# A change to a kernel

A Trainium2 kernel in raw Bass. Each change is traced through the code before it is run; then its result is given, and at the end why.

## The inputs

From the reference program:

~~~python
D_MODEL = 2048
BATCH = 1
SEQ = 256
DEPTH = 1
MIX_WIDTH = D_MODEL
ATTN_WIDTH = MIX_WIDTH // 2
REC_WIDTH = MIX_WIDTH - ATTN_WIDTH
N_ATTN_HEADS = 8
V_HEAD_DIM = ATTN_WIDTH // N_ATTN_HEADS
QK_NOPE_DIM = 128
QK_ROPE_DIM = 64
QK_HEAD_DIM = QK_NOPE_DIM + QK_ROPE_DIM
Q_LORA_RANK = 512
KV_LORA_RANK = 256
ROPE_THETA = 10000.0
Q_BLOCK = 128
N_REC_HEADS = 8
REC_HEAD_DIM = REC_WIDTH // N_REC_HEADS
CONV_WIDTH = 4
LRU_C = 8.0
N_PEER_HEADS = 8
PEER_TOPK = 16
N_KEYS = 128
N_EXPERTS = N_KEYS * N_KEYS
PEER_QUERY_DIM = 256
PEER_HALF = PEER_QUERY_DIM // 2
TOKEN_CHUNK = 128
EPS = 1e-6
OFF_CQ = 0
OFF_CKV = OFF_CQ + Q_LORA_RANK
OFF_KR = OFF_CKV + KV_LORA_RANK
OFF_XR = OFF_KR + QK_ROPE_DIM
OFF_YG = OFF_XR + REC_WIDTH
IN_COLS = OFF_YG + REC_WIDTH
DEPTH_2 = 2
GRID_W = 64
CTX_LEN = 256
D_MLSTM = D_MODEL // 2
N_MLSTM_HEADS = 4
MLSTM_HEAD_DIM = D_MLSTM // N_MLSTM_HEADS
MLSTM_CHUNK = 64
QK_CONV = 3
N_DIR = 2
D_POOL = D_MODEL - D_MLSTM
D_SGU = D_MODEL
def setup_inputs(seed=0):
    out = dict(first_inputs(seed))
    for name, value in second_inputs(seed + 1).items():
        if name != "x":
            out[name + "_2"] = value
    return out
def setup_inputs(seed=0):
    import zlib
    import numpy as np
    out = dict(_drawn_inputs(seed))
    spreads = {}
    factors = {'b_rgate': 4.877,
     'b_igate': 2.826,
     'ffn_norm_g': 7.313,
     'ctx_2': 8.0,
     'c_ctx_2': 6.251,
     'ada_b_2': 5.298,
     'conv_qk_2': 54.424,
     'b_igate_2': 64.0,
     'b_fgate_2': 3.56,
     'mh_norm_g_2': 8.0,
     'pool_scale_2': 8.0,
     'sgu_ln_g_2': 8.0,
     'sgu_ln_b_2': 45.24,
     'b_sp_2': 7.182}
    for name, (base, spread) in spreads.items():
        noise = np.random.default_rng([zlib.crc32(name.encode()), seed]).standard_normal(out[name].shape)
        drawn = base * np.exp(spread * noise) if base else spread * noise
        out[name] = __import__('jax').numpy.asarray(drawn.astype(out[name].dtype))
    for name, factor in factors.items():
        out[name] = (out[name] * factor).astype(out[name].dtype)
    return out
~~~

## The kernel

This version passes the check below. Parts that the changes do not touch are left out, as marked.

~~~python
from contextlib import ExitStack
import numpy as np
import concourse.bass as bass
from concourse import mybir
F32 = mybir.dt.float32
F32R = mybir.dt.float32r
I32 = mybir.dt.int32
U32 = mybir.dt.uint32
ALU = mybir.AluOpType
ACT = mybir.ActivationFunctionType
AX = mybir.AxisListType
P = 128
D = 2048
S = 256
TT = S // P
KD = D // P
EPS, LN_EPS = 1e-6, 1e-5
NH, DN, DR = 8, 128, 64
DQ = DN + DR
ATT = REC = 1024
QL, KVL = 512, 256
RG_C = 8.0
PH, PK, NKEY = 8, 16, 128
MH, MD = 4, 256
GRID_W = 64
POOL_WINDOWS = (2, 4, 8, 16)
PG = 256
SH = 8
ALPHA = 4.0 ** 0.25
NEG = -1.0e30
RING = 4
PIECES = 4
BANKS = 8
ROWS = 10
N_ADA = 3 * D // 512
ROW_LIST = [("u", 0, j) for j in range(P)]
ROW_LIST += [("u", 1, _j) for _j in range(P)]
ROW_LIST += [("v", _tt, _j) for _tt in range(TT) for _j in range(P)]
ROW_AT = {row: n for n, row in enumerate(ROW_LIST)}
FIRST_ROWS, FIRST_PLACES = 18, 6
def row_slot(n):
    return n % FIRST_PLACES if n < FIRST_ROWS else (n - FIRST_ROWS + FIRST_PLACES) % ROWS
ADA_ORDER = tuple(range(24))
ADA_START = (0,)
ADA_ATT = {2 * n - 1: n for n in range(1, 9)}
ADA_OUT = (9, 10)
ADA_PEER = (11, 12, 13, 14)
ADA_POST = (22, 23)
LAT = (("l_q", 0), ("l_q", 1), ("l_k", 0), ("l_k", 1), ("l_g", 0), ("l_v", 0), ("l_v", 1), ("l_u", 0), ("l_u", 1),
       ("l_o", 0), ("l_o", 1), ("l_zp", 0), ("l_zp", 1), ("l_z", 0), ("l_z", 1))
LAT_ADA = {("l_q", 0): 15, ("l_k", 0): 16, ("l_v", 0): 17, ("l_u", 0): 18, ("l_o", 0): 19, ("l_zp", 0): 20,
           ("l_z", 0): 21}
LAT_HEAD = {("l_u", 1): 0, ("l_o", 0): 1, ("l_o", 1): 2, ("l_zp", 0): 3}
LO_POOL = ("l_u", "l_o", "l_zp", "l_z")
COLS = {}
_at = 0
for _name, _n in (("mix_g", 16), ("q_g", 4), ("kv_g", 2), ("attn_g", 8), ("rec_g", 8), ("conv_w", 32),
                  ("conv_b", 8), ("b_rg", 8), ("b_ig", 8), ("lam", 8), ("conv_qk", 48), ("ada_b", 96),
                  ("b_sp", 8), ("cond", 32), ("b_i", 1), ("b_f", 1)):
    COLS[_name] = (_at, _n)
    _at += _n
NCOLS = _at
CONSTS = {}
_at = 0
for _name, _n in (("ident", 128), ("upto", 128), ("zeros", 128), ("from", 128), ("ones", 128), ("iota", 16),
                  ("freq", 32), ("sum4", 2)):
    CONSTS[_name] = (_at, _n)
    _at += _n
NCONSTS = _at
class Plan:
    def __init__(self):
        self.unit, self.slot, self.release, self.loads = {}, {}, [], []
        self.used = self.piece_used = 0
        self.lo = {"dve": 0, "pool": 0}
        self.piece, self.piece_release, self.piece_lo = {}, [], []
    def units(self, name, n):
        for i in range(n):
            self.unit[name, i] = len(self.unit)
    def gemm(self, name, chunks, slots, units, width):
        for c in range(chunks):
            for i in range(units):
                self.unit[name, c * units + i] = len(self.unit)
            for s in range(slots):
                self.slot[name, c, s] = len(self.loads)
                self.loads.append((name, c, s, width))
                if s < slots - 1:
                    self.used += 1
                    self.release.append(("used", self.used))
                else:
                    self.release.append(("unit", self.unit[name, (c + 1) * units - 1]))
# ... lines 91 to 107 left out
    def split_gemm(self, name, chunks, units):
        for c in range(chunks):
            self.split_chunk(name, c, units)
    def turn(self, c):
        self.unit["adaT", c] = len(self.unit)
    def ada(self, chunks):
        for n, c in enumerate(chunks):
            self.gemm(("ada", c), 1, 4, 1, 2048)
            if n:
                self.unit["adaT", chunks[n - 1]] = len(self.unit)
        if chunks:
            self.unit["adaT", chunks[-1]] = len(self.unit)
    def mlstm(self, h):
        for name in ("mb", "ms"):
            for i in (2 * h, 2 * h + 1):
                self.unit[name, i] = len(self.unit)
def make_plan():
    p = Plan()
    p.ada(ADA_START)
    p.units("xT", 8)
    p.gemm("in_q", 1, 4, 2, 2048)
# ... lines 129 to 136 left out
    p.units("qkT", 16)
    for step in range(2 * NH + 2):
        for name, lag in (("score", 0), ("probT", 1), ("pv", 2)):
            if 0 <= step - lag < 2 * NH:
                p.unit[name, step - lag] = len(p.unit)
        if step in ADA_ATT:
            p.ada((ADA_ATT[step],))
    p.units("rec_ss", 1)
    p.units("attT", 4)
    p.gemm("w_out", 4, 4, 2, 2048)
    p.ada(ADA_OUT)
    p.units("fT", 8)
    for c in range(4):
        p.gemm(("pq", c), 1, 4, 4, 2048)
        p.units(("psc", c), TT)
    p.ada(ADA_PEER)
    p.gemm("c_k", 2, 4, 4, 2048)
    p.gemm("c_g", 1, 1, 1, 256)
    p.gemm("c_v", 2, 4, 2, 2048)
    p.units("x2T", 8)
    for step in LAT:
        name, c = step
        if step in LAT_ADA:
            p.gemm(("ada", LAT_ADA[step]), 1, 4, 1, 2048)
        if name == "l_g":
            p.gemm("l_g", 1, 1, 1, 256)
        else:
            p.split_chunk(name, c, 4 if name in ("l_q", "l_k") else 2)
        if step in LAT_ADA:
            p.turn(LAT_ADA[step])
        if step == ("l_u", 0):
            p.units("gT", 1)
            p.mlstm(0)
        if step in LAT_HEAD:
            h = LAT_HEAD[step]
            for i in range(4):
                p.unit["mn", 4 * h + i] = len(p.unit)
            if h + 1 < MH:
                p.mlstm(h + 1)
        if step == ("l_zp", 1):
            p.units("rT", 4)
            p.units("yp", 4)
        if step == ("l_z", 0):
            for i in range(4):
                p.unit["yT", i] = len(p.unit)
# ... lines 182 to 184 left out
    p.split_gemm("w_even", 4, 2)
    p.ada(ADA_POST)
    p.units("x3T", 8)
    p.split_gemm("odd", 12, 2)
# ... lines 189 to 193 left out
def build(nc, t, out):
    plan = make_plan()
    ctx = ExitStack()
    with ctx:
        def sb(name, n, dt=F32):
            return ctx.enter_context(nc.sbuf_tensor(name, [P, n], dt))
        sems = {}
        def sem(name):
            if name not in sems:
                sems[name] = ctx.enter_context(nc.semaphore(name))
            return sems[name]
# ... lines 205 to 207 left out
        X = sb("X", TT * D)
        HT = sb("HT", KD * S)
        XN = sb("XN", TT * D)
        W = sb("W", 22336)
        base = ring_base + 4 * (RING + PIECES) * 2048
        assert nc.sbuf_base == base + 4 * (3 * 4096 + 22336)
        def over(name, words):
            return nc.alloc_sbuf_tensor_at(name, [P, KD * S], F32R, offset=base + 4 * words)\
                .ap().rearrange("p (k s) -> p k s", k=KD)
        HI = over("hi", 4096)
        LO_EVEN = over("lo_even", 12288)
        HI_Y = over("hi_y", 12288 + 16392)
        LO_Y = over("lo_y", 12288 + 10248)
        LO_ODD = over("lo_odd", 8192)
        GATE_W = nc.alloc_sbuf_tensor_at("gate_w", [P, 512], F32R, offset=base + 4 * (12288 + 10248)).ap()
        col = sb("col", NCOLS)
        cst = sb("cst", NCONSTS)
        ada = sb("ada", 2 * 48 * 2)
        stat = sb("stat", 288)
        pos = sb("pos", TT, I32)
        psum = ctx.enter_context(nc.psum_tensor("psum", [P, BANKS * 512], F32))
        def w(at, n):
            return W[:, at:at + n]
        heads_g = w(21144, 2 * DQ)
        trig = w(21568, 2 * TT * 32)
        def column(name, i=0):
            at = COLS[name][0] + i
            return col[:, at:at + 1]
        def column8(name):
            return col[:, COLS[name][0]:COLS[name][0] + 8]
        def const(name, lo=0, hi=None):
            at, n = CONSTS[name]
            return cst[:, at + lo:at + (n if hi is None else hi)]
        def st(at, n=1):
            return stat[:, at:at + n]
        IDENT = const("ident")
        ONES = const("ones")
        CAUSAL = cst[:, CONSTS["zeros"][0]:CONSTS["zeros"][0] + 256]
        FWD_MASK = cst[:, CONSTS["upto"][0]:CONSTS["upto"][0] + 256]
        BWD_MASK = CAUSAL
# ... lines 248 to 252 left out
        XR = w(0, 2072).rearrange("p (j s) -> p j s", j=8)
        GA = w(0, 2048)
        XC = w(2072, 2048)
        xc3 = XC.rearrange("p (j s) -> p j s", j=8)
        RR = w(4120, 2048)
        II = w(6168, 2048)
        YG = w(8216, 2048)
        WG = w(10264, 2048).rearrange("p (g h n) -> p g h n", g=2, h=8)
        TMP = w(10264, 2048)
        CQ = w(12312, 1024).rearrange("p (t n) -> p t n", t=TT)
        CKR = w(13336, 640).rearrange("p (t n) -> p t n", t=TT)
        CQT = w(13976, 1024).rearrange("p (k s) -> p k s", k=4)
        CKVT = w(15000, 512).rearrange("p (k s) -> p k s", k=2)
        QR = w(15512, 3072).rearrange("p (t n) -> p t n", t=TT)
        qr4 = w(15512, 3072).rearrange("p (t h n) -> p t h n", t=TT, h=NH)
        KV = X[:, :].rearrange("p (t n) -> p t n", t=TT)
        kv4 = X[:, :].rearrange("p (t h n) -> p t h n", t=TT, h=NH)
        kr4 = w(18584, 1024).rearrange("p (t h n) -> p t h n", t=TT, h=NH)
        SQ = w(19608, 1536)
        AO = w(12312, 2048).rearrange("p (t n) -> p t n", t=TT)
        SC = w(19608, 512).rearrange("p (b n) -> p b n", b=2)
        PR = w(20120, 512).rearrange("p (b n) -> p b n", b=2)
        PT = w(20632, 512).rearrange("p (b n) -> p b n", b=2)
        MIX = w(15512, 4096).rearrange("p (k s) -> p k s", k=KD)
        QT = HT[:, 0:2048].rearrange("p (h s) -> p h s", h=NH)
        KT = HT[:, 2048:4096].rearrange("p (h s) -> p h s", h=NH)
        QRT = XN[0:DR, 0:2048].rearrange("p (h s) -> p h s", h=NH)
        KRT = XN[0:DR, 2048:4096].rearrange("p (h s) -> p h s", h=NH)
        PQ = w(0, 4096).rearrange("p (k s) -> p k s", k=KD)
        KEYS = w(4096, 2048).rearrange("p (k n) -> p k n", k=KD)
        SS = w(6144, 4096).rearrange("p (t k n) -> p t k n", t=TT, k=16)
        GF = w(10240, 2048)
# ... lines 285 to 287 left out
        TOP = w(10432, 32).rearrange("p (h n) -> p h n", h=2)
        POS = w(10464, 32).bitcast(U32).rearrange("p (h n) -> p h n", h=2)
        HALF_I = w(10496, 64).bitcast(U32)
        HALF_F = w(10560, 64)
        PICK = w(10624, 64)
        CAND = w(10752, 512)
        cand4 = CAND.rearrange("p (h a b) -> p h a b", h=2, a=PK)
        cand3 = CAND.rearrange("p (h c) -> p h c", h=2)
        HOT = w(11264, 1024)
        EARLY_ROWS = nc.alloc_sbuf_tensor_at("early_rows", [P, PIECES * 2048], F32,
                                             offset=ring_base + 4 * RING * 2048).ap()
        ROW = [w(14336, 2048), w(12288, 2048)]
# ... lines 300 to 308 left out
        def row_place(n):
            slot = row_slot(n)
            return ROW[slot], sem(f"row_full{slot}"), 16 * slot_turn[n]
        def row_taken(eng, n):
            eng.wait_ge(sem("row_used"), n + 1)
        EIDX = w(21568, 256).bitcast(I32)
        PGATE = w(21824, 256)
        PACT = w(22080, 256)
        KC2 = w(16392, 2048).rearrange("p (j s) -> p j s", j=8)
        VC = w(18440, 2056).rearrange("p (t h n) -> p t h n", t=TT, h=MH)
        LIF = w(20496, 1024).rearrange("p (g s) -> p g s", g=2)
        QL2 = w(4096, 2048).rearrange("p (j s) -> p j s", j=8)
        KL2 = w(6144, 2048).rearrange("p (j s) -> p j s", j=8)
        VL = w(8192, 2056).rearrange("p (t h n) -> p t h n", t=TT, h=MH)
        DEC = [w(10248, 1024).rearrange("p (k s) -> p k s", k=4),
               w(11272, 1024).rearrange("p (k s) -> p k s", k=4)]
        GROWS = w(12296, 2048).rearrange("p (g s) -> p g s", g=4)
        ZP = w(12296, 2048).rearrange("p (t n) -> p t n", t=TT)
        OG = w(14344, 2048).rearrange("p (t n) -> p t n", t=TT)
        ZT = [w(14344 + 1024 * c, 1024).rearrange("p (t n) -> p t n", t=TT) for c in range(2)]
        UP = XN[:, 0:2048].rearrange("p (t n) -> p t n", t=TT)
        HM = XN[:, 2048:4096].rearrange("p (t n) -> p t n", t=TT)
        POOLW = w(4096, 2048).rearrange("p (k n) -> p k n", k=8)
        RT = w(6144, 2048).rearrange("p (k s) -> p k s", k=8)
        PSC = w(8192, 1024)
        MHG = w(9216, 1024)
        WHOLE_Y = w(4096, 2048).rearrange("p (b n) -> p b n", b=4)
        GBC = w(0, 2048)
        LNB = w(2048, 2048)
        LNG = w(6144, 2048)
        WHOLE = w(8192, 2048).rearrange("p (b n) -> p b n", b=4)
# ... lines 340 to 342 left out
        SLG = w(12288, 2048)
        SLB = w(14336, 2048)
        WSP = w(16384, 1024).rearrange("p (h n) -> p h n", h=SH)
        GBC1 = w(4096, 2048)
        LNG1 = w(17408, 2048)
        LNB1 = w(19456, 2048)
        ada_v = ada[:, :].rearrange("p (l k c) -> p l k c", l=2, k=48)
        POOLC = w(21568, 512)
        cond_s = sb("cond_s", 64)
        ADAROW = sb("adarow", 512)[:, :]
        def bank(key):
            b = plan.unit[key] % BANKS
            return psum[:, 512 * b:512 * b + 512]
        def wait_unit(eng, key):
            u = plan.unit[key]
            eng.wait_ge(sem(f"bank_full{u % BANKS}"), u // BANKS + 1)
        def give(ins, key):
            u = plan.unit[key]
            ins.then_inc(sem(f"bank_free{u % BANKS}"), 1)
        def gave(eng, key):
            u = plan.unit[key]
            eng.wait_ge(sem(f"bank_free{u % BANKS}"), u // BANKS + 1)
        def chain(eng, name):
            count = [0]
            def seq(ins):
                count[0] += 1
                ins.then_inc(sem(name), 1)
                eng.wait_ge(sem(name), count[0])
            return seq
# ... lines 372 to 396 left out
        def _(pool):
            nc.gpsimd.memset(cond_s[:, 32:64], 0.0).then_inc(sem("cond_zero"), 1)
            nc.gpsimd.memset(XR[:, :, 0:3], 0.0).then_inc(sem("padded"), 1)
            for n, (table, tt, j) in enumerate(ROW_LIST):
                if table == "u" and j % 32 == 0:
                    pool.wait_ge(sem(f"idx_ready{tt}"), j // 32 + 1)
                if slot_before[n] is not None:
                    row_taken(pool, slot_before[n])
                elif row_slot(n) == 6:
# ... lines 406 to 416 left out
            def whole_lo(name, hi, lo, whole, units):
                for i in units:
                    n = i // 2
                    pool.wait_ge(sem(name + "_act"), n + 1)
                    nc.gpsimd.tensor_tensor(lo[:, 2 * i:2 * i + 2, :],
                                            whole[:, n % 2, :].rearrange("p (a s) -> p a s", a=2),
                                            hi[:, 2 * i:2 * i + 2, :], ALU.subtract).then_inc(sem(name + "_pool"), 1)
            whole_lo("x2T", HI, LO_EVEN, WHOLE, range(0, 8, 2))
            for name, c in LAT:
                if name in LO_POOL:
                    for j in range(8):
# ... lines 428 to 438 left out
        def _(pe):
            def open_unit(key):
                u = plan.unit[key]
                if u >= BANKS:
                    pe.wait_ge(sem(f"bank_free{u % BANKS}"), u // BANKS)
                return bank(key)
            def close(ins, key):
                ins.then_inc(sem(f"bank_full{plan.unit[key] % BANKS}"), 1)
            def slot_of(name, c, s):
                n = plan.slot[name, c, s]
                pe.wait_ge(sem(f"slot_full{n % RING}"), 16 * (n // RING + 1))
                return ring[:, 2048 * (n % RING):2048 * (n % RING) + 2048]
# ... lines 451 to 465 left out
            def feature_gemm(name, chunks, rhs):
                for c in range(chunks):
                    o = [open_unit((name, 4 * c + m4)) for m4 in range(4)]
                    for s in range(4):
                        sl = slot_of(name, c, s)
                        for kk in range(4):
                            k = 4 * s + kk
                            for m4 in range(4):
                                m = nc.tensor.matmul(o[m4][:, 0:S], sl[:, kk * 512 + m4 * P:kk * 512 + m4 * P + P],
                                                     rhs[:, k, :], start=(k == 0), stop=(k == KD - 1))
                                if k == KD - 1:
                                    close(m, (name, 4 * c + m4))
                        if s < 3:
                            m.then_inc(sem("slot_used"), 1)
            def split_chunk(name, c, hi, lo, features, later=None):
                n_units = 4 if features else 2
                o = [open_unit((name, n_units * c + i)) for i in range(n_units)]
                for j in range(8):
                    n = plan.piece[name, c, j]
                    eng, count = plan.piece_lo[n]
                    pe.wait_ge(sem("lo_" + eng), count)
                    if j == 4 and later is not None:
                        wait_split(later, 4)
                    pc = split[:, 2048 * (n % PIECES):2048 * (n % PIECES) + 2048]
                    for kk in range(2):
                        k = 2 * j + kk
                        whi, wlo = pc[:, 512 * kk:512 * kk + 512], pc[:, 1024 + 512 * kk:1536 + 512 * kk]
                        for i in range(n_units):
# ... lines 494 to 500 left out
                            for b, (lhs, rhs) in enumerate(terms):
                                m = nc.tensor.matmul(dst, lhs, rhs, start=(k == 0 and b == 0),
                                                     stop=(k == KD - 1 and b == 2))
                            if k == KD - 1:
                                close(m, (name, n_units * c + i))
                    if j < 7:
                        m.then_inc(sem("piece_used"), 1)
            def split_gemm(name, chunks, lo):
                for c in range(chunks):
                    split_chunk(name, c, HI, lo, False)
            def ada_chunk(c):
                name = ("ada", c)
                if c == 0:
                    pe.wait_ge(sem("cond_ready"), 1)
# ... lines 515 to 523 left out
            def ada_turn(c):
                pe.wait_ge(sem("adarow_ready"), ADA_ORDER.index(c) + 1)
                o = open_unit(("adaT", c))
                for a in range(4):
                    m = nc.tensor.matmul(o[:, 2 * a:2 * a + 2], ADAROW[:, a * P:(a + 1) * P], const("sum4"),
                                         start=True, stop=True)
                close(m, ("adaT", c))
            def ada_group(chunks):
                for n, c in enumerate(chunks):
                    ada_chunk(c)
                    if n:
                        ada_turn(chunks[n - 1])
                if chunks:
                    ada_turn(chunks[-1])
            def gate_gemm(name, rhs):
                sl = slot_of(name, 0, 0)
                o = open_unit((name, 0))
                for g in range(2):
                    for k in range(KD):
                        m = nc.tensor.matmul(o[0:8, g * S:g * S + S], sl[:, k * 16 + 8 * g:k * 16 + 8 * g + 8],
                                             rhs[:, k, :], start=(k == 0), stop=(k == KD - 1))
                close(m, (name, 0))
            def split_gates(name, lo):
                pe.wait_ge(sem("gate_w_lo"), 1)
                o = open_unit((name, 0))
                for g in range(2):
                    for k in range(KD):
                        a = k * 16 + 8 * g
                        for b, (wt, x_) in enumerate(((GATE_W[:, a:a + 8], HI), (GATE_W[:, a:a + 8], lo),
                                                      (GATE_W[:, 256 + a:264 + a], HI))):
                            m = nc.tensor.matmul(o[0:8, g * S:g * S + S], wt, x_[:, k, :],
                                                 start=(k == 0 and b == 0), stop=(k == KD - 1 and b == 2))
                close(m, (name, 0))
            def transposes(name, tiles, src, first=0):
                for i in range(first, tiles // 2):
                    o = open_unit((name, i))
                    for kk in range(2):
                        for tt in range(TT):
                            m = nc.tensor.transpose(o[:, kk * S + tt * P:kk * S + (tt + 1) * P],
                                                    src(2 * i + kk, tt), IDENT)
                    close(m, (name, i))
            def wait_split(name, n=4):
                pe.wait_ge(sem(name + "_act"), n)
                pe.wait_ge(sem(name + "_pool"), n)
                pe.wait_ge(sem(name + "_dve"), n)
            def wait_T(name):
                pe.wait_ge(sem(name + "_act"), 4)
                pe.wait_ge(sem(name + "_dve"), 4)
            pe.wait_ge(sem("const_loaded"), 16)
            ada_group(ADA_START)
            pe.wait_ge(sem("xn_ready"), TT)
            transposes("xT", KD, lambda k, tt: xn3[:, tt, k * P:(k + 1) * P])
# ... lines 576 to 604 left out
            for step in range(2 * NH + 2):
# ... lines 606 to 629 left out
                if step in ADA_ATT:
                    ada_group((ADA_ATT[step],))
            pe.wait_ge(sem("rec_sq"), 1)
            o = open_unit(("rec_ss", 0))
# ... lines 634 to 640 left out
            token_gemm("w_out", 4, MIX)
            ada_group(ADA_OUT)
            pe.wait_ge(sem("fn_ready"), TT)
            transposes("fT", KD, lambda k, tt: xn3[:, tt, k * P:(k + 1) * P])
            wait_T("fT")
            pe.wait_ge(sem("keys_loaded"), 16)
            for c in range(4):
                feature_gemm(("pq", c), 1, ht)
                pe.wait_ge(sem("pq_ready"), 4 * c + 4)
                for tt in range(TT):
                    o = open_unit((("psc", c), tt))
                    for a in range(4):
                        k = 4 * c + a
                        m = nc.tensor.matmul(o[:, a * P:(a + 1) * P], PQ[:, k, tt * P:(tt + 1) * P], KEYS[:, k, :],
                                             start=True, stop=True)
                    close(m, (("psc", c), tt))
            ada_group(ADA_PEER)
            pe.wait_ge(sem("ctx_ready"), KD)
            feature_gemm("c_k", 2, ht)
            gate_gemm("c_g", ht)
            token_gemm("c_v", 2, ht)
            pe.wait_ge(sem("xlat_ready"), TT)
            transposes("x2T", KD, lambda k, tt: x3[:, tt, k * P:(k + 1) * P])
            ada_chunk(LAT_ADA[LAT[0]])
            wait_split("x2T")
            def latent_chunk(name, c):
                ada = LAT_ADA.get((name, c))
                if ada is not None and (name, c) != LAT[0]:
                    ada_chunk(ada)
                if name == "l_g":
                    split_gates("l_g", LO_EVEN)
                else:
                    split_chunk(name, c, HI, LO_EVEN, name in ("l_q", "l_k"))
                if ada is not None:
                    ada_turn(ada)
            def m_scores(h):
                for n in (2 * h, 2 * h + 1):
# ... lines 678 to 689 left out
            def m_head(h):
                for d in range(2):
                    pe.wait_ge(sem("prob2_ready"), 2 * h + d + 1)
                    for tt in range(TT):
                        key = ("mn", 4 * h + 2 * d + tt)
                        o = open_unit(key)
                        tiles = [0, 1] + ([2, 3] if (tt == 1) == (d == 0) else [2 + tt])
                        for n, kt in enumerate(tiles):
                            v = VC[:, kt, h, :] if kt < 2 else VL[:, kt - 2, h, :]
                            m = nc.tensor.matmul(o[:, 0:MD + 1], DEC[d][:, kt, tt * P:(tt + 1) * P], v,
                                                 start=(n == 0), stop=(n == len(tiles) - 1))
                        close(m, key)
            def gate_rows(name, layer):
                for i in range(4):
                    o = open_unit((name, i))
                    for a in range(4):
                        k = 32 + 4 * i + a
                        m = nc.tensor.matmul(o[:, a * P:(a + 1) * P],
                                             ada_v[:, layer, k, 0:1].to_broadcast([P, P]), IDENT,
                                             start=True, stop=True)
                    close(m, (name, i))
            y_src = lambda k, tt: UP[:, tt, k * P:(k + 1) * P] if k < 8 else HM[:, tt, (k - 8) * P:(k - 7) * P]
            for name, c in LAT[:8]:
                latent_chunk(name, c)
            pe.wait_ge(sem("rows_ready"), 1)
# ... lines 715 to 725 left out
            m_scores(0)
            for name, c in LAT[8:12]:
                latent_chunk(name, c)
                h = LAT_HEAD[name, c]
                m_head(h)
                if h + 1 < MH:
                    m_scores(h + 1)
            latent_chunk("l_zp", 1)
            pe.wait_ge(sem("poolc_loaded"), 16)
            pe.wait_ge(sem("up_ready"), 1)
# ... lines 736 to 745 left out
            for i in range(4):
                tt, pair = i // 2, i % 2
                o = open_unit(("yp", i))
                for a in range(2):
                    g = 2 * pair + a
                    for dd in range(2):
                        m = nc.tensor.matmul(o[:, a * PG:(a + 1) * PG], RT[:, 2 * g + dd, tt * P:(tt + 1) * P],
                                             POOLW[:, 2 * g + dd, :], start=(dd == 0), stop=(dd == 1))
                close(m, ("yp", i))
            latent_chunk("l_z", 0)
            pe.wait_ge(sem("yp_ready"), 1)
            transposes("yT", 8, y_src)
            latent_chunk("l_z", 1)
            pe.wait_ge(sem("ym_ready"), 1)
            transposes("yT", KD, y_src, first=4)
            pe.wait_ge(sem("ada0_ready"), 1)
            gate_rows("gb0", 0)
            wait_split("yT", 2)
            for c in range(4):
                split_chunk("w_even", c, HI_Y, LO_Y, False, later="yT" if c == 0 else None)
            ada_group(ADA_POST)
            pe.wait_ge(sem("x3_ready"), 2 * TT)
            transposes("x3T", KD, lambda k, tt: x3[:, tt, k * P:(k + 1) * P])
            wait_split("x3T")
            split_gemm("odd", 12, LO_ODD)
            pe.wait_ge(sem("wsp_loaded"), 16)
            pe.wait_ge(sem("v3_ready"), TT)
            for i in range(8):
                tt, pair = i // 4, i % 4
                o = open_unit(("sp", i))
                for a in range(2):
# ... lines 777 to 787 left out
        def _(act):
            seq = chain(act, "act_done")
            A = nc.scalar.activation
            def evac_T(name, dst, scale=None, bias=None):
                for i in range(0, 8, 2):
                    wait_unit(act, (name, i))
                    src = bank((name, i))
                    for kk in range(2):
                        k = 2 * i + kk
                        kw = {}
                        if scale is not None:
                            kw["scale"] = scale(k)
                        if bias is not None:
                            kw["bias"] = bias(k)
                        m = A(dst[:, k, :], src[:, kk * S:kk * S + S], ACT.Identity, **kw)
# ... lines 803 to 807 left out
            def split_T(name, scale=None, bias=None, hi=HI, whole=WHOLE, units=range(0, 8, 2)):
                for i in units:
# ... lines 810 to 814 left out
                    for kk in range(2):
                        k = 2 * i + kk
                        kw = {}
                        if scale is not None:
                            kw["scale"] = scale(k)
                        if bias is not None:
                            kw["bias"] = bias(k)
                        m = A(tmp[:, kk * S:kk * S + S], src[:, kk * S:kk * S + S], ACT.Identity, **kw)
# ... lines 823 to 828 left out
            def split_hi(name, c, first=0, last=8):
                for j in range(first, last):
                    n = plan.piece[name, c, j]
                    slot = plan.slot[name, c, j // 2]
                    if j % 2 == 0:
                        act.wait_ge(sem(f"slot_full{slot % RING}"), 16 * (slot // RING + 1))
                    if n >= PIECES:
                        kind, value = plan.piece_release[n - PIECES]
                        if kind == "piece":
                            act.wait_ge(sem("piece_used"), value)
                        else:
                            act.wait_ge(sem(f"bank_full{value % BANKS}"), value // BANKS + 1)
                    at = 2048 * (slot % RING) + 1024 * (j % 2)
                    A(split[:, 2048 * (n % PIECES):2048 * (n % PIECES) + 1024], ring[:, at:at + 1024], ACT.Copy)\
                        .then_inc(sem("hi_ready"), 1)
# ... lines 844 to 848 left out
            def ada_rows(c):
                key = (("ada", c), 0)
                wait_unit(act, key)
                n = ADA_ORDER.index(c)
                if n:
                    wait_unit(act, ("adaT", ADA_ORDER[n - 1]))
                m = A(ADAROW, bank(key), ACT.Copy)
                give(m, key)
                gave(act, key)
                act.sem_inc(sem("adarow_ready"), 1)
            def ada_columns(c):
                key = ("adaT", c)
                wait_unit(act, key)
                l, at = c // N_ADA, 4 * (c % N_ADA)
                for a in range(4):
                    m = A(ada_v[:, l, at + a, :], bank(key)[:, 2 * a:2 * a + 2], ACT.Identity,
                          bias=column("ada_b", 48 * l + at + a))
                    if a < 3:
                        m.then_inc(sem("ada_tiles"), 1)
                give(m, key)
            def ada_group(chunks):
                for n, c in enumerate(chunks):
                    ada_rows(c)
                    if n:
                        ada_columns(chunks[n - 1])
                if chunks:
                    ada_columns(chunks[-1])
            act.wait_ge(sem("cols_loaded"), 16)
            act.wait_ge(sem("cond_zero"), 1)
# ... lines 878 to 881 left out
            act.wait_ge(sem("ada_bias"), 2)
            ada_group(ADA_START)
            evac_T("xT", ht, scale=lambda k: column("mix_g", k))
            for name, n, dst, s0 in (("in_q", QL, CQ, 4), ("in_kv", KVL, CKR, 6)):
# ... lines 886 to 934 left out
            def exps(i):
                nk = P * (i % 2 + 1)
                act.wait_ge(sem("score_ready"), i + 1)
                if i >= 2:
                    wait_unit(act, ("probT", i - 2))
                A(PR[:, i % 2, 0:nk], SC[:, i % 2, 0:nk], ACT.Exp, bias=st(64 + i),
                  accum_out=st(80 + i)).then_inc(sem("prob_ready"), 1)
            def prob_T(i):
                nk = P * (i % 2 + 1)
                wait_unit(act, ("probT", i))
                m = A(PT[:, i % 2, 0:nk], bank(("probT", i))[:, 0:nk], ACT.Copy)
                give(m, ("probT", i))
                gave(act, ("probT", i))
                act.sem_inc(sem("probT_ready"), 1)
            def att_out(i):
                act.wait_ge(sem("recip_ready"), i + 1)
                wait_unit(act, ("pv", i))
                m = A(AO[:, i % 2, (i // 2) * P:(i // 2 + 1) * P], bank(("pv", i))[:, 0:P], ACT.Copy, scale=st(80 + i))
                give(m, ("pv", i))
            for step in range(2 * NH + 2):
# ... lines 955 to 957 left out
                if step in ADA_ATT:
                    ada_group((ADA_ATT[step],))
            for i in (2 * NH - 2, 2 * NH - 1):
                gave(act, ("pv", i))
# ... lines 962 to 968 left out
            act.dma_start(w(4096, 2048), t["keys"]).then_inc(sem("keys_loaded"), 16)
            ada_group(ADA_OUT)
            for tt in range(TT):
                act.wait_ge(sem("x1_ready"), 7 + tt)
# ... lines 973 to 980 left out
                    gave(act, key)
                    act.sem_inc(sem("pq_ready"), 1)
                for tt in range(TT):
                    key = (("psc", c), tt)
                    wait_unit(act, key)
                    m = A(SS[:, tt, 4 * c:4 * c + 4, :], bank(key), ACT.Copy)
                    give(m, key)
                    gave(act, key)
                    act.sem_inc(sem("psc_ready"), 1)
            wait_unit(act, (("pq", 3), 3))
            act.dma_start(HT[:, :], t["ctxT"]).then_inc(sem("ctx_loaded"), 16)
            def gate_exp(tt):
                act.wait_ge(sem("topd_ready"), tt + 1)
                A(PGATE[:, tt * P:(tt + 1) * P], PGATE[:, tt * P:(tt + 1) * P], ACT.Exp).then_inc(sem("tope_ready"), 1)
            gate_exp(0)
            ada_group(ADA_PEER)
            for c in ADA_PEER:
                gave(act, ("adaT", c))
            act.sem_inc(sem("ada0_ready"), 1)
            act.wait_ge(sem("ctx_loaded"), 16)
            for k in range(KD):
                m = A(ht[:, k, :], ht[:, k, :], ACT.Identity, scale=ada_v[:, 0, 16 + k, 1:2], bias=ada_v[:, 0, k, 1:2])
                m.then_inc(sem("ctx_ready"), 1)
            def gate_evac(name, at):
                wait_unit(act, (name, 0))
                o = bank((name, 0))
                seq(A(LIF[0:8, 0, at:at + S], o[0:8, 0:S], ACT.Identity, bias=column("b_i")[0:8, :]))
                m = A(LIF[0:8, 1, at:at + S], o[0:8, S:2 * S], ACT.Identity, bias=column("b_f")[0:8, :])
                give(m, (name, 0))
                gave(act, (name, 0))
            gate_evac("c_g", 0)
            def value_evac(name, dst):
                for i in range(4):
                    c, tt = i // 2, i % 2
                    wait_unit(act, (name, i))
                    m = A(dst[:, tt, 2 * c:2 * c + 2, 0:MD], bank((name, i)).rearrange("p (a s) -> p a s", a=2), ACT.Copy)
                    give(m, (name, i))
                gave(act, (name, 3))
# ... lines 1019 to 1028 left out
            def ln_squares(n, x, junk):
                act.wait_ge(sem("ln_mean"), n)
                for tt in range(TT):
                    if tt:
                        act.wait_ge(sem("ln_squares"), 2 * n - 1)
                    A(junk, x[:, tt, :], ACT.Square, bias=st(280 + tt), accum_out=st(282 + tt))\
                        .then_inc(sem("ln_squares"), 1)
            def value_chunk(c):
                for i in (2 * c, 2 * c + 1):
                    wait_unit(act, ("l_v", i))
                    m = A(VL[:, i % 2, 2 * c:2 * c + 2, 0:MD], bank(("l_v", i)).rearrange("p (a s) -> p a s", a=2),
                          ACT.Copy)
                    give(m, ("l_v", i))
                    gave(act, ("l_v", i))
                if c == 1:
                    act.sem_inc(sem("vl_ready"), 1)
            def lat_evac(dst, name, f, ready):
                def evac(c):
                    for i in (2 * c, 2 * c + 1):
                        wait_unit(act, (name, i))
                        m = A(dst[:, i % 2, 512 * c:512 * c + 512], bank((name, i)), f)
                        give(m, (name, i))
                        gave(act, (name, i))
                    if c == 1:
                        act.sem_inc(sem(ready), 1)
                return evac
            def gate_rows_l(c):
                gate_evac("l_g", S)
                seq(A(GROWS[0:8, 0, :], LIF[0:8, 1, :], ACT.Abs))
                seq(A(GROWS[0:8, 0, :], GROWS[0:8, 0, :], ACT.Exp, scale=-1.0))
                A(GROWS[0:8, 1, :], GROWS[0:8, 0, :], ACT.Ln, bias=1.0).then_inc(sem("fgate_ln"), 1)
            def conv_silu(dst, count):
                act.wait_ge(sem("conv_ready"), count)
                A(dst, dst, ACT.Silu).then_inc(sem("convs_done"), 1)
            def dec_exps(h):
                for n in (2 * h, 2 * h + 1):
                    act.wait_ge(sem("dec_ready"), n + 1)
                    A(DEC[n % 2], DEC[n % 2], ACT.Exp).then_inc(sem("decay_exp"), 1)
            def z_chunk(c):
                for i in (2 * c, 2 * c + 1):
                    wait_unit(act, ("l_z", i))
                    if i == 0:
                        act.wait_ge(sem("og_used"), 1)
                    m = A(ZT[c][:, i % 2, :], bank(("l_z", i)), ACT.Silu)
                    give(m, ("l_z", i))
                    gave(act, ("l_z", i))
                act.sem_inc(sem("zt_ready"), 1)
            def latent_hi(name, c, evac=None):
                at = LAT.index((name, c))
                before = LAT_ADA.get(LAT[at - 1]) if at else None
                if name == "l_g":
                    slot = plan.slot["l_g", 0, 0]
                    act.wait_ge(sem(f"slot_full{slot % RING}"), 16 * (slot // RING + 1))
                    A(GATE_W[:, 0:256], ring[:, 2048 * (slot % RING):2048 * (slot % RING) + 256], ACT.Copy)\
                        .then_inc(sem("gate_w_hi"), 1)
                else:
                    split_hi(name, c, 0, 4)
                if before is not None:
                    ada_columns(before)
                if evac is not None:
                    evac(LAT[at - 1][1])
                if (name, c) in LAT_ADA:
                    ada_rows(LAT_ADA[name, c])
                if name != "l_g":
                    split_hi(name, c, 4, 8)
            l_u = lat_evac(UP, "l_u", ACT.Copy, "up_ready")
            l_o = lat_evac(OG, "l_o", ACT.Sigmoid, "og_ready")
            l_zp = lat_evac(ZP, "l_zp", ACT.Silu, "zp_ready")
            latent_hi("l_q", 0)
            latent_hi("l_q", 1)
            latent_hi("l_k", 0)
            conv_silu(QL2, 16)
            latent_hi("l_k", 1)
            latent_hi("l_g", 0)
            latent_hi("l_v", 0)
            gate_rows_l(0)
            conv_silu(KL2, 24)
            latent_hi("l_v", 1, value_chunk)
            latent_hi("l_u", 0, value_chunk)
            act.wait_ge(sem("guard_sum"), 1)
            A(GROWS[0:8, 0:2, 0:S], GROWS[0:8, 0:2, S:2 * S], ACT.Exp, scale=-1.0).then_inc(sem("rows_ready"), 1)
            latent_hi("l_u", 1, l_u)
            dec_exps(0)
            l_u(1)
            latent_hi("l_o", 0)
            dec_exps(1)
            l_o(0)
            latent_hi("l_o", 1)
            dec_exps(2)
            l_o(1)
            latent_hi("l_zp", 0)
            dec_exps(3)
            wait_unit(act, ("ms", 7))
# ... lines 1122 to 1124 left out
            act.dma_start(PSC, t["pool_s"].to_broadcast([P, 1024])).then_inc(sem("psc_loaded"), 16)
            l_zp(0)
            latent_hi("l_zp", 1)
            l_zp(1)
            for i in range(4):
                wait_unit(act, ("rT", i))
# ... lines 1131 to 1133 left out
                act.sem_inc(sem("rT_ready"), 1)
            latent_hi("l_z", 0)
            latent_hi("l_z", 1, z_chunk)
            split_T("yT", hi=HI_Y, whole=WHOLE_Y, units=(0, 2))
            z_chunk(1)
# ... lines 1139 to 1150 left out
            ln_squares(1, x3, w(12328, 2048))
            ada_group(ADA_POST)
            for c in (20, 21) + ADA_POST:
                gave(act, ("adaT", c))
            act.sem_inc(sem("ada1_ready"), 1)
            act.wait_ge(sem("x3_ready"), 2 * TT)
# ... lines 1157 to 1197 left out
        def _(dve):
            seq = chain(dve, "dve_done")
            V = nc.vector
            TS, STT, TT_ = V.tensor_scalar, V.scalar_tensor_tensor, V.tensor_tensor
            def rstd(dst, src, n, eps):
                m = dst.shape[1]
                v, t_, y = st(240, m), st(248, m), st(256, m)
                seq(TS(v, src, 1.0 / n, eps, ALU.mult, ALU.add))
                seq(V.tensor_single_scalar(y.bitcast(I32), v.bitcast(I32), 1, ALU.logical_shift_right))
                seq(TS(y.bitcast(I32), y.bitcast(I32), -1.0, 1597463007.0, ALU.mult, ALU.add))
                seq(TS(v, v, -0.5, None, ALU.mult))
                for step in range(3):
                    seq(TT_(t_, y, y, ALU.mult))
                    seq(TT_(t_, t_, v, ALU.mult))
                    seq(STT(y if step < 2 else dst, t_, 1.5, y, ALU.add, ALU.mult))
            def evac_T(name, dst, scale=None, bias=None):
                for i in range(1, 8, 2):
                    wait_unit(dve, (name, i))
                    src = bank((name, i))
                    for kk in range(2):
                        k = 2 * i + kk
                        part = src[:, kk * S:kk * S + S]
                        if bias is not None:
                            m = TS(dst[:, k, :], part, scale(k), bias(k), ALU.mult, ALU.add)
                        elif scale is not None:
                            m = TS(dst[:, k, :], part, scale(k), None, ALU.mult)
                        else:
# ... lines 1225 to 1230 left out
            def split_T(name, lo, scale=None, bias=None, hi=HI, whole=WHOLE, units=range(1, 8, 2)):
                for i in units:
# ... lines 1233 to 1235 left out
                    for kk in range(2):
                        k = 2 * i + kk
                        part, o = src[:, kk * S:kk * S + S], tmp[:, kk * S:kk * S + S]
                        if scale is not None:
                            m = TS(o, part, scale(k), bias(k), ALU.mult, ALU.add)
                        else:
# ... lines 1242 to 1250 left out
            def split_lo(name, c, first=0, last=8):
                for j in range(first, last):
                    n = plan.piece[name, c, j]
                    slot = plan.slot[name, c, j // 2]
                    dve.wait_ge(sem("hi_ready"), n + 1)
                    at = 2048 * (slot % RING) + 1024 * (j % 2)
                    to = 2048 * (n % PIECES)
                    TT_(split[:, to + 1024:to + 2048], ring[:, at:at + 1024], split[:, to:to + 1024], ALU.subtract)\
                        .then_inc(sem("lo_dve"), 1)
# ... lines 1260 to 1277 left out
            MAGIC = 12582912.0
# ... lines 1279 to 1336 left out
            def wide(ap, n):
                return ap.unsqueeze(2).to_broadcast([P, NH, n])
            def over_heads(ap, n):
                return ap.unsqueeze(1).to_broadcast([P, NH, n])
            def rotate(z, tt):
                c, s = over_heads(cos[:, tt, :], 32), over_heads(sin[:, tt, :], 32)
                a, b = z[:, :, 0:32], z[:, :, 32:64]
                TT_(tmp[0], a, c, ALU.mult).then_inc(sem("rot"), 1)
                TT_(tmp[1], b, s, ALU.mult).then_inc(sem("rot"), 1)
                TT_(tmp[2], a, s, ALU.mult).then_inc(sem("rot"), 1)
                seq(TT_(tmp[3], b, c, ALU.mult))
                seq(TT_(a, tmp[0], tmp[1], ALU.subtract))
                seq(TT_(b, tmp[2], tmp[3], ALU.add))
# ... lines 1350 to 1456 left out
            def post(ins):
                issued[0] += 1
                ins.then_inc(sem("top_done"), 1)
                return issued[0]
# ... lines 1461 to 1508 left out
            def gates(tt):
                pg = PGATE[:, tt * P:(tt + 1) * P].rearrange("p (h n) -> p h n", h=PH)
                dve.wait_ge(sem("tope_ready"), tt + 1)
                seq(V.tensor_reduce(st(96, 8), pg, AX.X, ALU.add))
                seq(V.reciprocal(st(96, 8), st(96, 8)))
                seq(TT_(pg, pg, st(96, 8).unsqueeze(2).to_broadcast([P, PH, PK]), ALU.mult))
            def dots(tt, first, last):
                for j in range(first, last):
                    row, full, value = row_place(ROW_AT["u", tt, j])
                    dve.wait_ge(full, value)
                    c = tt * P + j
                    V.tensor_tensor_reduce(out=row, in0=row, in1=xn3[:, tt, :], scale=1.0,
                                           scalar=0.0, op0=ALU.mult, op1=ALU.add, accum_out=PACT[:, c:c + 1])\
                        .then_inc(sem("row_used"), 1)
            def dots_done(n):
                dve.wait_ge(sem("row_used"), n)
                dve.sem_inc(sem("dots_ready"), 1)
            def conv_unit(name, i, dst, c0):
                wait_unit(dve, (name, i))
                x_, y = bank((name, i))[:, 0:S], dst[:, i, :]
                seq(TS(y, x_, column("conv_qk", 16 + c0 + i), None, ALU.mult))
                seq(STT(y[:, 1:S], x_[:, 0:S - 1], column("conv_qk", c0 + i), y[:, 1:S], ALU.mult, ALU.add))
                m = STT(y[:, 0:S - 1], x_[:, 1:S], column("conv_qk", 32 + c0 + i), y[:, 0:S - 1], ALU.mult, ALU.add)
                give(m, (name, i))
                gave(dve, (name, i))
                dve.sem_inc(sem("conv_ready"), 1)
# ... lines 1535 to 1554 left out
            for tt in range(TT):
# ... lines 1556 to 1566 left out
                dve.sem_inc(sem("xlat_ready"), 1)
            dve.wait_ge(sem("ada0_ready"), 1)
            split_T("x2T", LO_EVEN, scale=lambda k: ada_v[:, 0, 16 + k, 0:1], bias=lambda k: ada_v[:, 0, k, 0:1])
            def lo_and_conv(name, c, units):
                split_lo(name, c, 0, 3)
                for args in units[0:2]:
                    conv_unit(*args)
                split_lo(name, c, 3, 5)
                for args in units[2:4]:
                    conv_unit(*args)
                split_lo(name, c, 5, 8)
            split_lo("l_q", 0)
            lo_and_conv("l_q", 1, [("l_q", i, QL2, 0) for i in range(4)])
            lo_and_conv("l_k", 0, [("l_q", i, QL2, 0) for i in range(4, 8)])
# ... lines 1581 to 1626 left out
            def key_scale(h, d, kt):
                at = 104 + 16 * kt + 8 * d + 4 * d + h
                return stat[:, at:at + 1]
            def guard(h, d, tt):
                at = 104 + 64 + 16 * tt + 8 * d + 4 * d + h
                return stat[:, at:at + 1]
# ... lines 1633 to 1700 left out
            def heads(ap):
                return ap.rearrange("p (h n) -> p h n", h=MH)
            def all_of(ap, n):
                return ap.unsqueeze(2).to_broadcast([P, MH, n])
# ... lines 1705 to 1760 left out
            def ln_means():
                seq(V.tensor_reduce(st(280, 2), st(264, 8).rearrange("p (t c) -> p t c", t=2), AX.X, ALU.add))
                TS(st(280, 2), st(280, 2), -1.0 / D, None, ALU.mult).then_inc(sem("ln_mean"), 1)
                ln[0] += 1
                dve.wait_ge(sem("ln_mean"), ln[0])
            def ln_deviations():
                dve.wait_ge(sem("ln_squares"), 2 * ln[0])
                rstd(st(282, 2), st(282, 2), D, LN_EPS)
# ... lines 1769 to 1805 left out
def column_major(v):
    return v.reshape(-1, P).T
def slots(w_, width, per):
    k, n = w_.shape
    tiles = k // P
    a = w_.reshape(tiles // per, per, P, n // width, width).transpose(3, 0, 2, 1, 4)
    return np.ascontiguousarray(a).reshape(n // width, tiles // per, P, per * width)
# ... lines 1813 to 1815 left out
    after = np.where(p[:, None] >= p[None, :], 0.0, NEG)
# ... lines 1817 to 1828 left out
def kernel(**i):
# ... lines 1830 to 1871 left out
    def on_rows(v):
        col_ = np.zeros((P, 1), np.float32)
        col_[0:8, 0] = v.reshape(8)
        return col_
# ... lines 1876 to 1886 left out
    t = {k[3:]: nc.dram_tensor(k, v.shape, mybir.dt.from_np(v.dtype), kind="ExternalInput").ap()
# ... lines 1888 to 1890 left out
    out = nc.dram_tensor("out", (S, D), F32, kind="ExternalOutput").ap()
# ... lines 1892 to 1894 left out
~~~

## The check

Each version is built for the chip and then run in the instruction-level simulator with its race detector on. The run must end, and the outputs must be finite and agree with the reference within bounds. A version can fail by a data race, a semaphore race, a deadlock, NaN or inf, wrong values, a read of memory that it has not written, or a refusal by the build. The simulator fills memory that was never written with NaN and refuses most reads of bytes that still belong to an earlier tile.

## Change 1, to the kernel above

~~~diff
--- before.py
+++ after.py
@@ -44,12 +44,11 @@
 ADA_START = (0,)
 ADA_ATT = {2 * n - 1: n for n in range(1, 9)}
 ADA_OUT = (9, 10)
-ADA_PEER = (11, 12, 13, 14)
 ADA_POST = (22, 23)
 LAT = (("l_q", 0), ("l_q", 1), ("l_k", 0), ("l_k", 1), ("l_g", 0), ("l_v", 0), ("l_v", 1), ("l_u", 0), ("l_u", 1),
        ("l_o", 0), ("l_o", 1), ("l_zp", 0), ("l_zp", 1), ("l_z", 0), ("l_z", 1))
-LAT_ADA = {("l_q", 0): 15, ("l_k", 0): 16, ("l_v", 0): 17, ("l_u", 0): 18, ("l_o", 0): 19, ("l_zp", 0): 20,
-           ("l_z", 0): 21}
+LAT_ADA = {("l_q", 0): 11, ("l_q", 1): 12, ("l_k", 0): 13, ("l_k", 1): 14, ("l_v", 0): 15, ("l_v", 1): 16,
+           ("l_u", 0): 17, ("l_u", 1): 18, ("l_o", 0): 19, ("l_zp", 0): 20, ("l_z", 0): 21}
 LAT_HEAD = {("l_u", 1): 0, ("l_o", 0): 1, ("l_o", 1): 2, ("l_zp", 0): 3}
 LO_POOL = ("l_u", "l_o", "l_zp", "l_z")
 COLS = {}
@@ -149,7 +148,6 @@
     for c in range(4):
         p.gemm(("pq", c), 1, 4, 4, 2048)
         p.units(("psc", c), TT)
-    p.ada(ADA_PEER)
     p.gemm("c_k", 2, 4, 4, 2048)
     p.gemm("c_g", 1, 1, 1, 256)
     p.gemm("c_v", 2, 4, 2, 2048)
@@ -654,7 +652,6 @@
                         m = nc.tensor.matmul(o[:, a * P:(a + 1) * P], PQ[:, k, tt * P:(tt + 1) * P], KEYS[:, k, :],
                                              start=True, stop=True)
                     close(m, (("psc", c), tt))
-            ada_group(ADA_PEER)
             pe.wait_ge(sem("ctx_ready"), KD)
             feature_gemm("c_k", 2, ht)
             gate_gemm("c_g", ht)
@@ -758,7 +755,7 @@
             latent_chunk("l_z", 1)
             pe.wait_ge(sem("ym_ready"), 1)
             transposes("yT", KD, y_src, first=4)
-            pe.wait_ge(sem("ada0_ready"), 1)
+            pe.wait_ge(sem("gate0_ready"), 1)
             gate_rows("gb0", 0)
             wait_split("yT", 2)
             for c in range(4):
@@ -993,8 +990,7 @@
                 act.wait_ge(sem("topd_ready"), tt + 1)
                 A(PGATE[:, tt * P:(tt + 1) * P], PGATE[:, tt * P:(tt + 1) * P], ACT.Exp).then_inc(sem("tope_ready"), 1)
             gate_exp(0)
-            ada_group(ADA_PEER)
-            for c in ADA_PEER:
+            for c in ADA_OUT:
                 gave(act, ("adaT", c))
             act.sem_inc(sem("ada0_ready"), 1)
             act.wait_ge(sem("ctx_loaded"), 16)
@@ -1091,11 +1087,15 @@
                     ada_rows(LAT_ADA[name, c])
                 if name != "l_g":
                     split_hi(name, c, 4, 8)
+            def gate_columns():
+                gave(act, ("adaT", 11))
+                act.sem_inc(sem("gate0_ready"), 1)
             l_u = lat_evac(UP, "l_u", ACT.Copy, "up_ready")
             l_o = lat_evac(OG, "l_o", ACT.Sigmoid, "og_ready")
             l_zp = lat_evac(ZP, "l_zp", ACT.Silu, "zp_ready")
             latent_hi("l_q", 0)
             latent_hi("l_q", 1)
+            gate_columns()
             latent_hi("l_k", 0)
             conv_silu(QL2, 16)
             latent_hi("l_k", 1)
~~~

### Trace

**Step 1. The hunks in order.**
- Constants: `ADA_PEER` goes. `LAT_ADA` grows from 7 entries to 11, carrying chunks 11 to 21, and now has `("l_q", 1)`, `("l_k", 1)`, `("l_v", 1)` and `("l_u", 1)`.
- `make_plan`: `p.ada(ADA_PEER)` goes, which is 8 units and 16 ring loads. The LAT loop gains the same 8 units and 16 loads in other places.
- PE: `ada_group(ADA_PEER)` goes, and `gate_rows("gb0", 0)` waits on `gate0_ready`.
- ACT: the same group goes. `ada0_ready` now follows `gave` for chunks 9 and 10.
- ACT: `gate_columns` waits for chunk 11's columns and raises `gate0_ready`, after `latent_hi("l_q", 1)`.

**Step 2. Is every ada column written before it is read?** `N_ADA` is 12, and chunk c writes layer c//12, columns 4*(c%12) to +3. The context transform and the x2T split read layer 0 columns 0 to 31, which are chunks 0 to 7. All of those are done by `ADA_OUT` at the latest. `gate_rows` reads columns 32 to 47, chunks 8 to 11, and chunk 11 is the only late one. `latent_hi("l_q", 1)` has `before = 11` and calls `ada_columns(11)`. `gave(act, ("adaT", 11))` then precedes the increment of `gate0_ready`. The Trainium skill's PSUM page says the ScalarE queue is strict FIFO, so chunks 8 to 10 were issued earlier, and 9 and 10 are waited for by name. The new semaphore has one increment and one wait.

**Step 3. Does the `ADAROW` order still hold?** `ADA_ORDER` is 0 to 23. The groups give 0, 1 to 8, 9 and 10, LAT gives 11 to 21, and `ADA_POST` gives 22 and 23. The index waits in `ada_rows` and `ada_turn` therefore still match.

**Step 4. Bank numbers in the LAT part.** Let U be the first unit of x2T. The plan gives: x2T U..U+7, ada11 +8, l_q0 +9..12, adaT11 +13, ada12 +14, l_q1 +15..18, adaT12 +19, ada13 +20, l_k0 +21..24, adaT13 +25, ada14 +26, l_k1 +27..30, adaT14 +31, l_g +32, ada15 +33, l_v0 +34,35, adaT15 +36, ada16 +37, l_v1 +38,39, adaT16 +40, ada17 +41, l_u0 +42,43, adaT17 +44, gT +45, mb +46,47, ms +48,49, ada18 +50, l_u1 +51,52, adaT18 +53. Each unit opens only after the unit 8 before it has been given back.

**Step 5. First new step, `("l_q", 1)`.** The loads are ada12 ×4, then l_q1 ×4. With `RING = 4`, the load of l_q1 slot 0 takes the place of ada12 slot 0 and needs its release. ACT runs `split_hi("l_q", 1, 0, 4)` first, which waits for l_q1 slots 0 and 1 to fill. Can PE run ada12 by then? Unit +14 needs +6, an x2T unit, which is free. `ada_turn(11)` needs rows 11, copied during `latent_hi("l_q", 0)`, and the bank of +5, an x2T unit. So ada12 runs and the slots fill. PE then opens +15..18, needing +7, +8, +9 and +10. The last two are l_q units 0 and 1, which DVE frees after `split_lo(name, c, 0, 3)`. Those pieces are available, so the step advances.

**Step 6. Middle steps.** ada13 (+20) needs +12, l_q unit 3, converted during l_q1. ada14 (+26) needs +18, l_q unit 7, converted during l_k0. ada16 (+37) needs +29, l_k unit 6. The DVE lines for l_k's conversions are left out, but ACT's `conv_silu(KL2, 24)` stands before `latent_hi("l_v", 1, value_chunk)`, so those conversions must come before l_v1's split in any case. None of these three units waits on an evacuation that ACT makes only after its own split. That is the property to test at the last new step.

**Step 7. Last new step, `("l_u", 1)`.** Counting again from l_u unit 0: l_u0 has two units (0, 1), adaT17 is 2, gT is 3, `mlstm(0)` adds mb 0, mb 1, ms 0, ms 1 (4 to 7), and ada18 is 8. So ada18 shares the bank of `("l_u", 0)`, and PE's `pe.wait_ge(sem(f"bank_free{u % BANKS}"), u // BANKS)` is met only after `("l_u", 0)` has been given back.

Who gives it back? Only `lat_evac` for l_u, through `give(m, (name, i))` on ACT. Its call for c = 0 comes from `latent_hi("l_u", 1, l_u)`, where `evac(LAT[at - 1][1])` stands after:

`split_hi(name, c, 0, 4)`

That call, at j = 0, runs `act.wait_ge(sem(f"slot_full{slot % RING}"), 16 * (slot // RING + 1))` for l_u1 slot 0.

**Step 8. What fills that slot?** The loads are ada18 s0..s3, then l_u1 s0..s3. The load of l_u1 s0 lies 4 after ada18 s0, so it takes the same ring place. `gemm` gave ada18 s0 the release `("used", ...)`, an increment made by PE when the slot's matmuls are done. The body of `ada_chunk` and the loading code are partly left out. Yet the matmuls of ada18 must write the bank of ada18's unit, and the plan fixes both the bank and the release.

The cycle is then:
- ACT waits for l_u1 slot 0 to be full.
- The load waits for PE to use ada18 slot 0.
- PE waits for the bank of `("l_u", 0)` to be free.
- ACT would free it in `l_u(0)`, which is behind its own wait in the same in-order queue.

**Step 9. Could anything break the cycle?** `m_scores(0)` and gT come before ada18 on PE and free other banks. The pieces on the GpSimd side follow `split_hi`, so they cannot help. In the version before, l_u1 had no ada chunk. Its slots filled without PE opening a new bank, the first four pieces were split, and `l_u(0)` then freed the bank l_u1 wanted. The new chunk between the two removes exactly that path.

**Step 10. Remaining places.** `("l_o", 0)`, with ada19 at +62, needs +54, an mn unit of head 0. ada19 was in that step before too, and the step lies past the stop.

**Step 11. Weighing.** Steps 2 and 3 close the data and order questions. The cycle of steps 7 and 8 has no timing in it and occurs on every schedule, with nothing found that would fail earlier. The forecast is a deadlock at ada chunk 18, before the second l_u chunk.

Verdict before the run: it deadlocks (chance of passing: 4 in 100).

### Result

The version deadlocked.

~~~text
DeadlockException: Deadlock detected!
simulate(): machine quiescent with 17 timeline(s) still parked — deadlock:
  core 0 I-10588: parked on SemWait { wait: SyncWait { sync_type: semaphore, id: 102, ant_name: Some("slot_full1"), wait_mode: sem_ge_imm, wait_value: Some(752), wait_reg: None }, receive_overhead_ns: 4 }
  core 0 I-14714: parked on SemWait { wait: SyncWait { sync_type: semaphore, id: 233, ant_name: Some("decay_exp"), wait_mode: sem_ge_imm, wait_value: Some(1), wait_reg: None }, receive_overhead_ns: 11 }
  core 0 I-2770: parked on SemWait { wait: SyncWait { sync_type: semaphore, id: 135, ant_name: Some("hi_ready"), wait_mode: sem_ge_imm, wait_value: Some(57), wait_reg: None }, receive_overhead_ns: 35 }
[cut]
~~~

## Trying a fix

Steps 7 and 8 found it. `hi_ready` 57 is the first l_u1 piece after 56; `decay_exp` 1 stands behind `latent_hi("l_u", 1, l_u)`; `slot_full1` 752, filling 47, is likely ACT's wait. The message is cut. l_u1 must carry no ada chunk; freeing `("l_u", 0)` early leaves adaT18 blocking `ms` 3.

~~~diff
--- before.py
+++ after.py
@@ -45,9 +45,9 @@
 ADA_ATT = {2 * n - 1: n for n in range(1, 9)}
 ADA_OUT = (9, 10)
-ADA_POST = (22, 23)
+ADA_POST = (21, 22, 23)
 LAT = (("l_q", 0), ("l_q", 1), ("l_k", 0), ("l_k", 1), ("l_g", 0), ("l_v", 0), ("l_v", 1), ("l_u", 0), ("l_u", 1),
        ("l_o", 0), ("l_o", 1), ("l_zp", 0), ("l_zp", 1), ("l_z", 0), ("l_z", 1))
 LAT_ADA = {("l_q", 0): 11, ("l_q", 1): 12, ("l_k", 0): 13, ("l_k", 1): 14, ("l_v", 0): 15, ("l_v", 1): 16,
-           ("l_u", 0): 17, ("l_u", 1): 18, ("l_o", 0): 19, ("l_zp", 0): 20, ("l_z", 0): 21}
+           ("l_u", 0): 17, ("l_o", 0): 18, ("l_zp", 0): 19, ("l_z", 0): 20}
 LAT_HEAD = {("l_u", 1): 0, ("l_o", 0): 1, ("l_o", 1): 2, ("l_zp", 0): 3}
 LO_POOL = ("l_u", "l_o", "l_zp", "l_z")
@@ -1151,5 +1151,5 @@
             ln_squares(1, x3, w(12328, 2048))
             ada_group(ADA_POST)
-            for c in (20, 21) + ADA_POST:
+            for c in (20,) + ADA_POST:
                 gave(act, ("adaT", c))
             act.sem_inc(sem("ada1_ready"), 1)
~~~

From l_u0 to w_even the units and ring loads regain the spacing of the passing kernel, so l_u1 fills without a new bank. Chunks 12 to 19 still precede x3T, and chunk 21 feeds only the layer 1 gate, behind `ada1_ready`. The new risk is a third chunk after w_even; its banks need only w_even units, and `ada_group` already handled four chunks. A left-out line that fixes the count could still fail. Chance of passing: 88 in 100.

The patched version passed the check.

The pass confirms that the cycle goes once l_u1 carries no ada chunk; it was not run on a chip. It cures the fault and gives up one overlap: chunk 21 now follows w_even in `ADA_POST`. "l_u1 must carry no ada chunk" is too strong: by the printed lines, `l_u(0)` and `ada_columns(18)` both placed before the waits would also open these two cycles (not run). The edited `gave` loop still waits for chunks 20 to 23, since `ADA_POST` now holds 21.

## Why change 1 failed

The rule is in the code: a bank is reused after 8 units and a ring slot after 4 loads. Before the change, no chunk's loads stood between l_u0 and l_u1, so l_u1's slots filled without a new bank and `l_u(0)` was reached. The Trainium skill's TensorE page says that ScalarE's queue is strict FIFO and that matmuls start in program order, so a chip should hang too (inferred, not run).

The trace in hindsight. Steps 7 and 8 decided it, and the result bears out their cycle. The recount holds for steps 5 and 6: ada12, 13, 14 and 16 need +6, +12, +18 and +29, as written, and the stop at l_u1's first piece shows that the run got past all of them. Step 6 rested partly on left-out conversion lines for l_k, and step 8 on the left-out body of `ada_chunk` and the loading code; the stop agrees with both. The failing run does not test steps 2 and 3 beyond the stop, but the patched version keeps `gate0_ready` and the ascending chunk order, and it passed.

To carry over. When a weight chunk is inserted into a shared ring and bank rotation, count which unit lies 8 before each new one, and before each later unit, such as `ms` 3, whose unit 8 before has changed. Then check that the engine freeing it does so before waiting on a load whose release needs PE to get past the unit that waits for that bank.
